# A change to a kernel

A Trainium2 kernel in raw Bass. Each change is traced through the code before it is run; then its result is given, and at the end why.

## The inputs

From the reference program:

~~~python
D_MODEL = 1024
BATCH = 1
SEQ = 512
DEPTH = 1
CHUNK = 64
RET_HEADS = 4
RET_QK_DIM = 256
RET_V_DIM = 256
RET_QK = RET_HEADS * RET_QK_DIM
RET_V = RET_HEADS * RET_V_DIM
POOL_WINDOWS = (2, 4, 8, 16)
POOL_GROUPS = 4
POOL_GROUP_DIM = 256
POOL_WIDTH = POOL_GROUPS * POOL_GROUP_DIM
N_BRANCH = 2
IN_WIDTH = 2 * RET_QK + 2 * RET_V + POOL_WIDTH + N_BRANCH * D_MODEL
D_FF = 2816
ROPE_BASE = 10000.0
NORM_EPS = 1e-6
FFN_RES_WEIGHT = 0.5
D_MIX = D_MODEL
D_CONV = D_MIX // 2
CONV_GROUPS = 8
CONV_GROUP_DIM = D_CONV // CONV_GROUPS
CONV_WIDTH = 3
GDN_HEADS = 4
GDN_HEAD_DIM = (D_MIX - D_CONV) // GDN_HEADS
GDN_WIDTH = GDN_HEADS * GDN_HEAD_DIM
GDN_CONV_WIDTH = 4
GDN_CHUNK = 64
D_IN_PROJ = 3 * D_CONV + 4 * GDN_WIDTH + 2 * GDN_HEADS
_drawn_inputs = setup_inputs
def setup_inputs(seed=0):
    out = dict(first_inputs(seed))
    for name, value in second_inputs(seed + 1).items():
        if name != "x":
            out[name + "_2"] = value
    return out
def setup_inputs(seed=0):
    import zlib
    import numpy as np
    out = dict(_drawn_inputs(seed))
    spreads = {}
    factors = {'norm_ffn1': 3.792,
     'norm_mix': 2.679,
     'gate_bias': 8.0,
     'pool_scale': 4.948,
     'norm_ffn2': 5.662,
     'gdn_dt_bias_2': 64.0,
     'gdn_out_norm_2': 3.844,
     'ffn2_norm_2': 3.477,
     'gdn_A_log_2': 8.0}
    for name, (base, spread) in spreads.items():
        noise = np.random.default_rng([zlib.crc32(name.encode()), seed]).standard_normal(out[name].shape)
        drawn = base * np.exp(spread * noise) if base else spread * noise
        out[name] = __import__('jax').numpy.asarray(drawn.astype(out[name].dtype))
    for name, factor in factors.items():
        out[name] = (out[name] * factor).astype(out[name].dtype)
    return out
~~~

## The kernel

This version passes the check below. Parts that the changes do not touch are left out, as marked.

~~~python
from contextlib import ExitStack
import numpy as np
import concourse.bass as bass
from concourse import mybir
F32 = mybir.dt.float32
F32R = mybir.dt.float32r
ALU = mybir.AluOpType
ACT = mybir.ActivationFunctionType
P = 128
S = 512
D = 1024
KD = D // P
FF = 2816
KF = FF // P
EPS = 1e-6
NT = S // P
HEADS = 4
DK = 256
# ... lines 19 to 21 left out
SLOTS = 4
LIMIT = 211968
LEAD = 2
TILES = 8
# ... lines 26 to 29 left out
FIRST, NB = {}, 0
# ... lines 31 to 33 left out
OUT0, _n = {}, 0
for _name, _count in PHASES:
    OUT0[_name] = _n
# ... lines 37 to 103 left out
RING = {job: int(bank) for job, bank in zip([job for job in PE_ORDER if job[0] in BANKED and job not in
                                             [("ab", (part,)) for part in range(1, 4)]], BANKS)}
VEC = {}
NV = 0
for _name, _n2 in [("norm_ffn1", 8), ("norm_mix", 8), ("gate_bias", 16), ("pool_scale", 8), ("norm_ffn2", 8),
                   ("norm_final", 8), ("ffn1_norm_2", 8), ("mix_norm_2", 8), ("conv_short_w_2", 12),
                   ("conv_out_norm_2", 4), ("gdn_conv_w_2", 48), ("gdn_out_norm_2", 1), ("ffn2_norm_2", 8),
                   ("final_norm_2", 8), ("A_log", 4), ("dt_bias", 4), ("w_ab", 64)]:
    VEC[_name] = NV
    NV += _n2
C_ONES, C_IDENT, C_EPS, C_ONE, C_EDGE = 0, 128, 256, 257, 258
NC0 = C_EDGE + 4 * PADP
C_COS, C_SIN, C_DECAY = 0, S, 2 * S
NC1 = 6 * S
C_TRI, C_STRICT, C_LEVEL = 0, 128, 256
# ... lines 119 to 124 stand in the diff
        def sbuf_at(name, offset, shape, dt=F32):
            with ExitStack() as c:
                if offset:
                    c.enter_context(nc.sbuf_tensor(name + "_below", [P, offset // 4], F32))
                t = c.enter_context(nc.sbuf_tensor(name, [P] + list(shape), dt))
            size = 4 * int(np.prod(shape))
            top[0] = max(top[0], offset + size)
            return t, offset + (size + 31) // 32 * 32
        def sem(name):
            return ctx.enter_context(nc.semaphore(name))
# ... lines 135 to 138 left out
        w_raw, _ = sbuf_at("w_raw", at, [SLOTS, TILES * P])
        w_lo, at = sbuf_at("w_lo", at, [SLOTS, TILES * P], F32R)
        w_hi, at = sbuf_at("w_hi", at, [SLOTS, TILES * P], F32R)
        square, at = sbuf_at("square", at, [2, S])
        sumsq, at = sbuf_at("sumsq", at, [S])
        ident_r, at = sbuf_at("ident_r", at, [P], F32R)
        root, at = sbuf_at("root", at, [8])
        inv, at = sbuf_at("inv", at, [8])
        rstd, at = sbuf_at("rstd", at, [S])
# ... lines 148 to 152 left out
        hid_hi, a = sbuf_at("hid_hi", arena, [KF, S], F32R)
        hid_lo, a = sbuf_at("hid_lo", a, [KF, S], F32R)
# ... lines 155 to 162 left out
        pooled_hi, half = sbuf_at("pooled_hi", arena, [KD, S], F32R)
        pooled_lo, b = sbuf_at("pooled_lo", half, [KD, S], F32R)
        merged1, half = sbuf_at("merged1", arena, [KD, S])
# ... lines 166 to 209 left out
        acc = [ctx.enter_context(nc.psum_tensor(f"acc{i}", [P, S], F32)) for i in range(4)]
        sums = ctx.enter_context(nc.psum_tensor("sums", [P, S], F32))
        mixb = [ctx.enter_context(nc.psum_tensor(f"mixb{i}", [P, S], F32)) for i in range(3)]
        ones, ident = cst[:, C_ONES:C_ONES + P], cst[:, C_IDENT:C_IDENT + P]
        eps, one = cst[:, C_EPS:C_EPS + 1], cst[:, C_ONE:C_ONE + 1]
        def vcol(name, j, n=1):
            return vec[:, VEC[name] + j:VEC[name] + j + n]
# ... lines 217 to 236 left out
        loaded = [sem(f"loaded{i}") for i in range(SLOTS)]
        hi_split = sem("hi_split")
        lo_split = sem("lo_split")
        block_done = sem("block_done")
        drained = sem("drained")
        sq_done = sem("sq_done")
        sq_summed = sem("sq_summed")
# ... lines 244 to 247 left out
        summed = sem("summed")
        rooted = sem("rooted")
# ... lines 250 to 258 left out
        hid_done = sem("hid_done")
# ... lines 260 to 277 left out
        weighted = sem("weighted")
        av_done = sem("av_done")
        ret_copied = sem("ret_copied")
        ret_normed = sem("ret_normed")
        ret_gated = sem("ret_gated")
        merged_sum = sem("merged_sum")
# ... lines 284 to 289 stand in the diff
        ab_copied = sem("ab_copied")
        ab_ready = sem("ab_ready")
        ab_act = sem("ab_act")
        g_cum = sem("g_cum")
        conv_done = sem("conv_done")
        conv_sig = sem("conv_sig")
# ... lines 296 to 351 left out
        def counter(engine, semaphore):
            count = [0]
            def step(instruction):
                count[0] += 1
                instruction.then_inc(semaphore, 1)
                engine.wait_ge(semaphore, count[0])
# ... lines 358 to 368 stand in the diff
                ("ffn2_norm_2", "mix2_out", 1.0), (None, "ffn3_out", 0.5)]
        FFN_NORM = [0, 2, 3, 5]
        block = ctx.enter_context(nc.Block())
        @block.sync
        def _(sp):
            sp.dma_start(vec[:, :], vectors).then_inc(tables_loaded, 16)
            sp.dma_start(w_raw[:, 0, :], weights[0]).then_inc(loaded[0], 16)
            for i in range(4):
                sp.dma_start(h[:, 2 * i:2 * i + 2, :], x_t[:, 2 * i:2 * i + 2, :]).then_inc(x_loaded[i], 16)
            for i in range(1, 4):
                sp.dma_start(w_raw[:, i, :], weights[i]).then_inc(loaded[i], 16)
                if i == 1:
                    sp.dma_start(cst[:, :], const0).then_inc(cst_loaded, 16)
            with sp.Fori(1, NB // SLOTS) as turn:
# ... lines 383 to 392 stand in the diff
                w = slice(j * P, (j + 1) * P)
                pe.matmul(bank, w_hi[:, slot, w], hi, start=start, stop=False)
                pe.matmul(bank, w_hi[:, slot, w], lo, start=False, stop=False)
                return pe.matmul(bank, w_lo[:, slot, w], hi, start=False, stop=stop)
            def take_block(n):
                pe.wait_ge(lo_split, n + 1)
            def take_bank(a):
                if a >= 4:
                    pe.wait_ge(drained, a - 3)
            def dense(n, a, hi, lo, middle=None, tiles=None):
                take_block(n)
                take_bank(a)
                for k in range(KD):
                    if tiles:
                        pe.wait_ge(tiles, k + 1)
                    last = product(n % SLOTS, k, acc[a % 4][:, :], hi[:, k, :], lo[:, k, :], k == 0, k == KD - 1)
                    if k == 3 and middle:
                        middle()
                last.then_inc(block_done, 1)
            def norm_sum(name, sources, wait, value):
                pe.wait_ge(wait, value)
                if SUM[name]:
                    pe.wait_ge(rooted, SUM[name])
                for i, source in enumerate(sources):
                    last = pe.matmul(sums[:, :], ones, source, start=i == 0, stop=i == len(sources) - 1)
                last.then_inc(summed, 1)
            def token_sums(name):
                pe.wait_ge(rooted, SUM[name])
                for t in range(NT):
                    last = pe.matmul(sums[:, t:t + 1], sumsq[:, t * P:(t + 1) * P], ones[:, 0:1], start=True, stop=True)
                last.then_inc(summed, 1)
            def ffn(f):
                first, out0 = FIRST[f"ffn{f}_in"], OUT0[f"ffn{f}_in"]
                r = FFN_NORM[f]
                for k in range(KD):
                    pe.wait_ge(x_done, KD * r + k + 1)
                    if k == 0:
                        take_block(first)
                        take_bank(out0)
                    last = product(0, k, acc[0][:, :], x_hi[:, k, :], x_lo[:, k, :], k == 0, k == KD - 1)
                last.then_inc(block_done, 1)
                if f:
                    norm_sum(f"norm{r}", [sumsq[:, :]], sq_summed, KD * (r + 1))
                dense(first + 1, out0 + 1, x_hi, x_lo)
                if f == 0:
                    pe.wait_ge(cst_loaded, 16)
                    pe.wait_ge(odd_summed, KD // 2)
                    norm_sum("norm0", [sumsq[:, :], sumsq2[:, :]], sq_summed, KD)
                if f == 2:
                    norm_sum("norm3b", [sumsq2[:, :]], sq2_summed, KD)
                dense(first + 2, out0 + 2, x_hi, x_lo)
                dense(first + 3, out0 + 3, x_hi, x_lo)
                with pe.Fori(1, 2 * KF // SLOTS) as i:
                    for b in range(SLOTS):
                        pe.wait_ge(lo_split, SLOTS * i + (first + b + 1))
                        pe.wait_ge(drained, SLOTS * i + (out0 + b - 3))
                        for k in range(KD):
# ... lines 450 to 467 stand in the diff
                    if kind == "gate":
                        if phase == "ret_up" and m == 0:
                            tail = f"ret{HEADS - 1}"
                            dense(first, out0, x_hi, x_lo, middle=lambda: norm_sum(
                                tail, [square[:, 0, :], square[:, 1, :]], ret_copied, 2 * HEADS))
                        else:
                            dense(first + j, out0 + j, x_hi, x_lo)
                    else:
                        if m == 0 and phase == "pool_up":
                            pe.wait_ge(drained, OUT0["pool_mix"] + 8)
                        dense(first + j, out0 + j, hi, lo, tiles=mix_done if m == 0 and phase == "ret_up" else None)
            emptied = {}
            ring = [acc[2], acc[3]] + mixb
            def take(job, semaphore, value):
# ... lines 482 to 484 left out
                elif at < 2:
                    pe.wait_ge(drained, OUT0["gdn"])
                emptied[at] = (semaphore, value)
                return ring[at]
            def piece(i):
                j, k = i // KD, i % KD
                n, a = FIRST["gdn"], OUT0["gdn"]
# ... lines 492 to 506 left out
                if k == KD - 1:
                    last.then_inc(block_done, 1)
# ... lines 509 to 514 left out
            def ab(part):
# ... lines 516 to 519 left out
                pe.wait_ge(x_done, KD * 4 + 2 * part + 2)
# ... lines 521 to 530 left out
            def cum(i):
# ... lines 532 to 535 left out
                pe.matmul(bank[:, 16:32], ones, sm("g"), start=True, stop=True).then_inc(ab_done, 1)
            def k_sum(hd):
                if hd == 0:
                    pe.wait_ge(rooted, SUM["tok4"] + 1)
                pe.wait_ge(l2_sq, hd + 1)
                for t in range(NT):
                    col = HEADS * t + hd
# ... lines 543 to 545 left out
            def q_sum(hd):
# ... lines 547 to 549 left out
                for t in range(NT):
                    col = 16 + HEADS * t + hd
# ... lines 552 to 676 left out
            def conv_spread(i):
                bank = take(("cspread", (i,)), c_normed, i + 1)
                pe.wait_ge(inverted, i + 1)
                for t in range(NT):
                    for g in range(2):
                        half = slice(64 * g, 64 * g + 64)
# ... lines 683 to 705 left out
            def values(half):
                n, a = FIRST[("v", "v2")[half]], OUT0[("v", "v2")[half]]
                for part in range(4):
# ... lines 709 to 721 left out
                    last.then_inc(block_done, 1)
# ... lines 723 to 727 left out
            for g in range(4):
# ... lines 729 to 735 left out
                last.then_inc(block_done, 1)
            gated_mix("pool_up", mix_hi, mix_lo)
            n, a = FIRST["heads"], OUT0["heads"]
            for hd in range(HEADS):
# ... lines 740 to 762 left out
                for e in range(2):
# ... lines 764 to 767 left out
                    col = hd * DK + e * P
# ... lines 769 to 775 left out
            for m, ks in [(0, range(KD - 1)), (1, range(KD - 1)), (0, range(KD - 1, KD)),
# ... lines 777 to 780 left out
                for k in ks:
                    if m == 0:
                        pe.wait_ge(merged_done, k + 1)
                    last = product((n + m) % SLOTS, k, acc[(a + m) % 4][:, :], merged_hi[:, k, :], merged_lo[:, k, :],
                                   k == 0, k == KD - 1)
                if ks[-1] == KD - 1:
                    last.then_inc(block_done, 1)
# ... lines 788 to 791 left out
            n, a = FIRST["mix2_out"], OUT0["mix2_out"]
            for m in range(KD):
# ... lines 794 to 799 left out
                else:
                    take_bank(a + m)
                for i in range(HEADS):
                    if m == 0:
                        pe.wait_ge(o_split, NT)
                    last = product((n + m // 2) % SLOTS, 4 * (m % 2) + i, acc[(a + m) % 4][:, :], gdn_hi[:, i, :],
# ... lines 806 to 812 stand in the diff
                if n < NB:
                    slot = n % SLOTS
                    act.wait_ge(loaded[slot], 16 * (n // SLOTS + 1))
                    act.activation(w_hi[:, slot, :], w_raw[:, slot, :], ACT.Copy).then_inc(hi_split, 1)
            def split_in_loop(b, turn):
                slot = b % SLOTS
                act.wait_ge(loaded[slot], 16 * turn + 16 * (b // SLOTS + 1))
                act.activation(w_hi[:, slot, :], w_raw[:, slot, :], ACT.Copy).then_inc(hi_split, 1)
            def residual(r, m):
                gain, phase, _ = NORM[r]
                act.wait_ge(drained, OUT0[phase] + m + 1)
                i = KD * r + m
                if i >= 2:
                    act.wait_ge(sq_summed, i - 1)
                act.activation(square[:, m % 2, :], h[:, m, :], ACT.Square).then_inc(sq_done, 1)
                if r == 3:
                    act.wait_ge(chained, m + 1)
                    if m >= 2:
                        act.wait_ge(sq2_summed, m - 1)
# ... lines 832 to 837 stand in the diff
            def ffn(f):
                first, out0 = FIRST[f"ffn{f}_in"], OUT0[f"ffn{f}_in"]
                def half_pair(b, i, turn, u):
                    if isinstance(i, int):
                        split(first + SLOTS * i + b + LEAD)
                    else:
                        split_in_loop(b + LEAD, turn)
                def turn_of(i):
                    q0 = 2 * i
                    turn = i + first // SLOTS
                    for u in range(2):
                        half_pair(2 * u, i, turn, u)
                        act.wait_ge(drained, 2 * q0 + (out0 + 2 * u + 1))
                        act.activation(f_sig[:, u, :], f_gate[:, u, :], ACT.Sigmoid).then_inc(f_sig_done, 1)
                        half_pair(2 * u + 1, i, turn, u)
                        act.wait_ge(drained, 2 * q0 + (out0 + 2 * u + 2))
                        act.activation(hid_hi[:, q0 + u, :], f_hid[:, u, :], ACT.Copy).then_inc(hid_hi_done, 1)
                r = FFN_NORM[f]
                split(first + LEAD)
                take_root(f"norm{r}", 1.0 / D, r_one[:, :] if f == 2 else rstd[:, :])
                split(first + 1 + LEAD)
                if f == 2:
                    act.wait_ge(h_chain, 1)
                    act.activation(rstd[:, :], rstd[:, :], ACT.Sqrt, scale=1.0 / D, bias=eps).then_inc(rooted, 1)
                split(first + 2 + LEAD)
                for u in range(2):
                    act.wait_ge(drained, out0 + 2 * u + 1)
                    act.activation(f_sig[:, u, :], f_gate[:, u, :], ACT.Sigmoid).then_inc(f_sig_done, 1)
                    if u:
                        split(first + 2 * u + 1 + LEAD)
                    act.wait_ge(drained, out0 + 2 * u + 2)
                    act.activation(hid_hi[:, u, :], f_hid[:, u, :], ACT.Copy).then_inc(hid_hi_done, 1)
                with act.Fori(1, 2 * KF // SLOTS) as i:
                    turn_of(i)
                first, r = FIRST[f"ffn{f}_out"], [1, 3, 4, 6][f]
# ... lines 873 to 879 stand in the diff
                for j, (kind, m) in enumerate(GATED):
                    split(first + j + LEAD)
                    if kind == "gate":
                        if phase == "ret_up" and m == 0:
                            ret_tail_root(HEADS - 1)
                        act.wait_ge(drained, out0 + j + 1)
                        act.activation(m_sig[:, m % 2, :], m_tmp[:, m % 2, :], ACT.Sigmoid,
                                       bias=vcol("gate_bias", KD * branch + m)).then_inc(m_sig_done, 1)
                        if phase == "ret_up" and m == 0:
                            ret_tail_split(HEADS - 1)
                    elif phase == "ret_up":
                        act.wait_ge(merged_sum, m + 1)
                        act.activation(merged_hi[:, m, :], merged1[:, m, :], ACT.Copy).then_inc(merged_hi_done, 1)
            def ret_tail_root(hd):
                take_root(f"ret{hd}", 1.0 / DK, sumsq[:, :])
            def ret_tail_split(hd):
                for e in range(2):
                    act.wait_ge(ret_gated, 2 * hd + e + 1)
                    act.activation(mix_hi[:, 2 * hd + e, :], r_raw[:, e, :], ACT.Copy).then_inc(mix_hi_done, 1)
            split(0)
            act.wait_ge(tables_loaded, 16)
            for m in range(KD):
                act.wait_ge(x_loaded[m // 2], 16)
                act.activation(x_hi[:, m, :], h[:, m, :], ACT.Copy, scale=vcol("norm_ffn1", m)).then_inc(x_hi_done, 1)
            split(1)
            for m in range(0, KD, 2):
                if m >= 4:
                    act.wait_ge(sq_summed, m - 2)
                act.activation(square[:, m // 2 % 2, :], h[:, m, :], ACT.Square).then_inc(sq_done, 2)
                if m >= 4:
                    act.wait_ge(odd_summed, m // 2 - 1)
                act.activation(square2[:, m // 2 % 2, :], h[:, m + 1, :], ACT.Square).then_inc(odd_done, 1)
            act.wait_ge(cst_loaded, 16)
            act.activation(ident_r[:, :], ident, ACT.Copy).then_inc(ident_done, 1)
            ffn(0)
            n, a = FIRST["pool_in"], OUT0["pool_in"]
            def pooled_split(j):
                act.wait_ge(pool_out_done, j + 1)
                act.activation(pooled_hi[:, j, :], p_out[:, j % 2, :], ACT.Copy).then_inc(pooled_hi_done, 1)
# ... lines 919 to 927 left out
            for g in range(4):
                split(n + g + LEAD)
                act.wait_ge(block_done, n + g + 1)
                for m in range(2):
                    j = 2 * g + m
                    act.activation(mix_hi[:, j, :], acc[(a + j) % 4][:, :], ACT.Copy,
                                   scale=vcol("pool_scale", j)).then_inc(mix_hi_done, 1)
            gated_mix("pool_up", 0)
            n, a = FIRST["heads"], OUT0["heads"]
            for hd in range(HEADS):
# ... lines 938 to 950 left out
                for e in range(2):
# ... lines 952 to 956 left out
                    act.activation(square[:, e, :], bank[:, :], ACT.Square).then_inc(ret_copied, 1)
# ... lines 958 to 975 left out
            def ab_copy(i):
                act.wait_ge(ab_done, 1)
                act.activation(c_gate[0:8, 0, :], ring[RING["ab", (0,)]][0:8, :], ACT.Copy).then_inc(ab_copied, 1)
# ... lines 979 to 995 left out
            def sigmoid(s):
# ... lines 997 to 1003 left out
                else:
                    act.wait_ge(conv_done, CONV.index(name) + 1)
                    source = c_acc[:, CONV.index(name) % 2, :]
                act.activation(c_sig[:, s % 2, :], source, ACT.Sigmoid).then_inc(conv_sig, 1)
            def square_k(hd):
# ... lines 1009 to 1011 left out
                act.activation(square[:, hd % 2, :], k_t[:, hd, :], ACT.Square).then_inc(l2_sq, 1)
            def square_q(hd):
                act.wait_ge(l2_summed, HEADS + hd - 1)
                act.wait_ge(silu_done, SILU_OF[f"q{hd}"] + 1)
                act.activation(square[:, hd % 2, :], q_t[:, hd, :], ACT.Square).then_inc(l2_sq, 1)
            def key_root(i):
                act.wait_ge(l2_summed, HEADS)
                act.activation(sm("nk"), sums[:, 0:16], ACT.Sqrt, bias=eps).then_inc(k_rooted, 1)
            def key_copy(hd):
                act.wait_ge(k_turned, hd + 1)
                act.activation(k_tk[:, :, hd, :], bank_of("turnk", hd)[:, 0:NT - 1, :], ACT.Copy).then_inc(k_copied, 1)
# ... lines 1023 to 1025 left out
            def lower_copy(c):
                act.wait_ge(l_turned, c + 1)
                act.activation(chunk(lower_t, c), bank_of("turnl", c), ACT.Copy).then_inc(lt_copied, 1)
            def x_copy(c, k):
                act.wait_ge(x_turned[c], k + 1)
                act.activation(chunk(lower_x, c), bank_of("turnx", c, k), ACT.Copy).then_inc(x_copied[c], 1)
            def new_copy(c):
                act.wait_ge(vn_done, c + 1)
                act.activation(v_tk[:, c, :, :], bank_of("vn", c), ACT.Copy).then_inc(vn_copied, 1)
            def query_scale(c):
# ... lines 1036 to 1038 left out
                for hd in range(HEADS):
                    last = act.activation(chunk(lower_x, c)[:, hd, :], bank[:, hd, :], ACT.Copy,
                                          scale=sm("e_cum")[:, 4 * c + hd:4 * c + hd + 1])
# ... lines 1042 to 1048 left out
            def out_root(c):
                act.wait_ge(om_done, c + 1)
                m = sm("msq")[:, 4 * c:4 * c + 4]
                act.activation(m, m, ACT.Sqrt).then_inc(o_rooted, 1)
            def out_hi(c):
                act.wait_ge(o_gated, c + 1)
                act.activation(chunk(gdn_hi, c), chunk(z_t, c), ACT.Copy).then_inc(o_hi, 1)
            def conv_square(i):
                act.wait_ge(l2_summed, min(2 * HEADS, 2 * HEADS - 1 + i))
                if i >= 2:
                    act.wait_ge(summed, SUM[f"conv{i - 2}"] + 1)
                act.wait_ge(drained, a + BLOCKS.index(f"b{i}") + 1)
                act.activation(square[:, i % 2, :], c_y[:, i % 2, :], ACT.Square).then_inc(c_sq, 1)
            def conv_root(i):
                act.wait_ge(c_mean, i + 1)
                act.activation(root[:, 0:8], root[:, 0:8], ACT.Sqrt).then_inc(rooted, 1)
            def first_tap(ci):
                name = CONV[ci]
                act.wait_ge(drained, a + BLOCKS.index(name) + 1)
                if ci >= 2:
                    act.wait_ge(silu_done, SILU_OF[CONV[ci - 2]] + 1)
                act.activation(c_acc[:, ci % 2, :], c_raw[:, ci % 2, 1:1 + S], ACT.Copy,
                               scale=vcol("gdn_conv_w_2", HEADS * "qkv".index(name[0]) + int(name[1]))).then_inc(tap_done, 1)
            def conv_first_tap(i):
                act.wait_ge(drained, a + BLOCKS.index(f"h{i}") + 1)
                act.wait_ge(silu_done, max(ALL_OF[kind] for kind in "kqv"))
                if i >= 2:
                    act.wait_ge(drained, a + BLOCKS.index(f"b{i - 2}") + 1)
                act.activation(c_acc[:, i % 2, :], c_raw[:, i % 2, 2:2 + S], ACT.Copy,
                               scale=vcol("conv_short_w_2", i)).then_inc(c_tap_done, 1)
            def conv_hi(i):
# ... lines 1080 to 1083 left out
                act.activation(final_hi[:, i, :], c_y[:, i % 2, :], ACT.Copy).then_inc(c_hi, 1)
# ... lines 1085 to 1092 left out
            n, a = FIRST["mix2_out"], OUT0["mix2_out"]
            for m in range(KD):
                i = KD * 5 + m
                act.wait_ge(drained, a + m + 1)
                act.activation(x_hi[:, m, :], h[:, m, :], ACT.Copy, scale=vcol("ffn2_norm_2", m)).then_inc(x_hi_done, 1)
                act.wait_ge(sq_summed, i - 1)
                act.activation(square[:, m % 2, :], h[:, m, :], ACT.Square).then_inc(sq_done, 1)
# ... lines 1100 to 1106 stand in the diff
            def split(n):
                if n < NB:
                    slot = n % SLOTS
                    dve.wait_ge(hi_split, n + 1)
                    dve.tensor_tensor(w_lo[:, slot, :], w_raw[:, slot, :], w_hi[:, slot, :].bitcast(F32),
                                      ALU.subtract).then_inc(lo_split, 1)
            def residual(r, m):
                gain, phase, scale = NORM[r]
                if phase:
                    a = OUT0[phase] + m
                    first = FIRST[phase]
                    dve.wait_ge(block_done, first + (3 * m + 3 if phase.startswith("ffn") else m + 1))
                    if r == 4 and m == 0:
                        dve.wait_ge(h_final, KD)
                    dve.scalar_tensor_tensor(h[:, m, :], acc[a % 4][:, :], scale, h[:, m, :], ALU.mult,
                                             ALU.add).then_inc(drained, 1)
                if r == 3:
                    dve.wait_ge(sq_done, KD * r + m + 1)
                    dve.tensor_scalar(h[:, m, :], h[:, m, :], vcol("norm_final", m), None,
                                      ALU.mult).then_inc(chained, 1)
                if gain:
# ... lines 1128 to 1133 stand in the diff
                dve.wait_ge(normed, WIDE[name] + 1)
            def token_inverse(name):
                dve.wait_ge(rooted, SUM[name] + 1)
                step(dve.reciprocal(rtok[:, 0:4], root[:, 0:4]))
            def ffn(f):
                first, out0 = FIRST[f"ffn{f}_in"], OUT0[f"ffn{f}_in"]
# ... lines 1140 to 1142 left out
                invert_root(f"norm{r}", r_one[:, :] if f == 2 else rstd[:, :])
                if f == 2:
                    dve.wait_ge(summed, SUM["norm3b"] + 1)
                    step(dve.tensor_tensor(rstd[:, :], sums[:, :], r_one[:, :], ALU.mult))
                    dve.tensor_tensor(rstd[:, :], rstd[:, :], r_one[:, :], ALU.mult).then_inc(h_chain, 1)
                    invert_root("norm3b", rstd[:, :])
                    step(dve.tensor_tensor(rstd[:, :], rstd[:, :], r_one[:, :], ALU.mult))
                for u in range(2):
                    dve.wait_ge(block_done, first + 2 * u + 1)
                    dve.tensor_tensor(f_gate[:, u, :], acc[2 * u][:, :], rstd[:, :], ALU.mult).then_inc(drained, 1)
                    split(first + u + 2 + LEAD)
                    dve.wait_ge(block_done, first + 2 * u + 2)
                    dve.wait_ge(f_mul_done, KF * f + u + 1)
                    dve.tensor_tensor(f_hid[:, u, :], acc[2 * u + 1][:, :], f_mul[:, u, :],
                                      ALU.mult).then_inc(drained, 1)
                with dve.Fori(1, 2 * KF // SLOTS) as i:
                    for u in range(2):
                        for b in (2 * u, 2 * u + 1):
                            slot = (b + LEAD) % SLOTS
                            dve.wait_ge(hi_split, SLOTS * i + (first + b + LEAD + 1))
                            dve.tensor_tensor(w_lo[:, slot, :], w_raw[:, slot, :], w_hi[:, slot, :].bitcast(F32),
                                              ALU.subtract).then_inc(lo_split, 1)
                            dve.wait_ge(block_done, SLOTS * i + (first + b + 1))
                            if b % 2 == 0:
                                dve.tensor_tensor(f_gate[:, u, :], acc[b][:, :], rstd[:, :],
                                                  ALU.mult).then_inc(drained, 1)
                            else:
                                dve.wait_ge(f_mul_done, 2 * i + (KF * f + u + 1))
                                dve.tensor_tensor(f_hid[:, u, :], acc[b][:, :], f_mul[:, u, :],
                                                  ALU.mult).then_inc(drained, 1)
                first, r = FIRST[f"ffn{f}_out"], [1, 3, 4, 6][f]
# ... lines 1174 to 1180 stand in the diff
                    split(first + j + LEAD)
                    if phase == "ret_up" and j == 0:
                        ret_tail_inverse(HEADS - 1)
                    dve.wait_ge(block_done, first + j + 1)
                    bank = acc[(out0 + j) % 4][:, :]
                    if kind == "gate":
# ... lines 1187 to 1190 left out
                        dve.tensor_tensor(m_tmp[:, m % 2, :], bank, rstd[:, :], ALU.mult).then_inc(drained, 1)
# ... lines 1192 to 1198 left out
                    else:
                        dve.tensor_tensor(m_tmp[:, m % 2, :], bank, m_sig[:, m % 2, :], ALU.mult).then_inc(drained, 1)
                        dve.wait_ge(drained, out0 + j + 1)
                        dve.tensor_tensor(merged1[:, m, :], merged1[:, m, :], m_tmp[:, m % 2, :],
                                          ALU.add).then_inc(merged_sum, 1)
# ... lines 1204 to 1208 left out
            def ret_tail_norm(hd):
                for e in range(2):
                    dve.tensor_tensor(r_raw[:, e, :], r_raw[:, e, :], sumsq[:, :], ALU.mult).then_inc(ret_normed, 1)
# ... lines 1212 to 1222 left out
            for i in range(KD // 2):
# ... lines 1224 to 1226 left out
                else:
                    dve.wait_ge(odd_summed, i)
                    dve.tensor_tensor(sumsq2[:, :], sumsq2[:, :], square2[:, i % 2, :], ALU.add).then_inc(odd_summed, 1)
# ... lines 1230 to 1235 left out
            for b in range(16):
                half, j = b // 8, 4 * (b // 8) + b % 4
# ... lines 1238 to 1245 left out
                if b % 8 < 4:
                    dve.wait_ge(block_done, n + b + 1)
# ... lines 1248 to 1251 left out
                elif b % 4 == 3:
                    dve.wait_ge(block_done, n + b + 1)
# ... lines 1254 to 1376 left out
            def evacuate(j):
# ... lines 1378 to 1380 left out
                bank, scale = acc[j % 2][:, :], rstd[:, :]
# ... lines 1382 to 1388 left out
                elif kind == "c":
                    dve.wait_ge(ab_done, 2)
                    out, scale = c_gate[:, u, :], rstd2[:, :]
                elif kind == "h":
# ... lines 1393 to 1396 left out
                    out, scale = c_raw[:, u, 4:], c_gate[:, u, :]
                else:
# ... lines 1399 to 1403 left out
                    out, scale = c_y[:, u, :], c_acc[:, u, :]
# ... lines 1405 to 1456 left out
                dve.tensor_tensor(chunk(level_mp, c), bank_of("first", c, i), over_heads(C_LEVEL + (i + 1) * P),
                                  ALU.mult).then_inc(p_copied[c], 1)
# ... lines 1459 to 1463 left out
            def value_scale(hd):
# ... lines 1465 to 1467 left out
                scale = ch("beta_n")[:, :, hd].unsqueeze(2).to_broadcast([P, NT, W2])
# ... lines 1469 to 1488 left out
            def out_add(c):
# ... lines 1490 to 1493 left out
                else:
                    dve.wait_ge(oq_done, c)
                    dve.wait_ge(r_done, c)
                    dve.tensor_tensor(chunk(level_mp, c), bank_of("av", c), chunk(lower_x, c), ALU.add).then_inc(o_done, 1)
            def out_mean(c):
# ... lines 1499 to 1501 left out
                dve.scalar_tensor_tensor(m, m, 1.0 / W2, sm("e_q")[:, 4 * c:4 * c + 4], ALU.mult,
                                         ALU.add).then_inc(om_done, 1)
# ... lines 1504 to 1528 left out
            def conv_mean(i):
                dve.wait_ge(summed, SUM[f"conv{i}"] + 1)
                if i:
                    dve.wait_ge(inverted, i)
                dve.scalar_tensor_tensor(root[:, 0:8].rearrange("p (t g) -> p t g", t=NT),
                                         sums[:, 0:8].rearrange("p (t g) -> p t g", t=NT), 1.0 / 64,
                                         sm("e_conv")[:, 0:4].unsqueeze(2).to_broadcast([P, NT, 2]), ALU.mult,
                                         ALU.add).then_inc(c_mean, 1)
            def conv_inverse(i):
                dve.wait_ge(rooted, SUM[f"conv{i}"] + 1)
                if i:
                    dve.wait_ge(spread, i)
                dve.reciprocal(inv[:, 0:8], root[:, 0:8]).then_inc(inverted, 1)
# ... lines 1542 to 1560 left out
            n, a = FIRST["mix2_out"], OUT0["mix2_out"]
            def mixed_lo(m):
                dve.wait_ge(x_hi_done, KD * 5 + m + 1)
                dve.scalar_tensor_tensor(x_lo[:, m, :], h[:, m, :], vcol("ffn2_norm_2", m), x_hi[:, m, :].bitcast(F32),
                                         ALU.mult, ALU.subtract).then_inc(x_done, 1)
            for m in range(KD):
                if m % 2 == 0:
                    dve.wait_ge(half_done, 4 + m // 2 + 1)
                else:
                    dve.wait_ge(block_done, n + m // 2 + 1)
                dve.tensor_tensor(h[:, m, :], acc[(a + m) % 4][:, :], h[:, m, :], ALU.add).then_inc(drained, 1)
                if m:
                    mixed_lo(m - 1)
                if m % 2 and m < KD - 1:
                    split(n + m // 2 + LEAD)
# ... lines 1576 to 1585 stand in the diff
            def add_square(r, m):
                i = KD * r + m
# ... lines 1588 to 1594 stand in the diff
                    pool.tensor_tensor(sumsq[:, :], sumsq[:, :], square[:, m % 2, :], ALU.add).then_inc(sq_summed, 1)
                if r == 3:
                    pool.wait_ge(sq2_done, m + 1)
                    if m == 0:
                        pool.tensor_copy(sumsq2[:, :], square2[:, 0, :]).then_inc(sq2_summed, 1)
                    else:
                        pool.wait_ge(sq2_summed, m)
                        pool.tensor_tensor(sumsq2[:, :], sumsq2[:, :], square2[:, m % 2, :],
                                           ALU.add).then_inc(sq2_summed, 1)
            def ffn(f):
                out0 = OUT0[f"ffn{f}_in"]
                with pool.Fori(0, KF // 2) as i:
                    for u in range(2):
                        q = 2 * i + (KF * f + u)
                        pool.wait_ge(f_sig_done, q + 1)
                        pool.tensor_tensor(f_mul[:, u, :], f_gate[:, u, :], f_sig[:, u, :], ALU.mult).then_inc(f_step, 1)
                        pool.wait_ge(f_step, q + 1)
                        pool.tensor_tensor(f_mul[:, u, :], f_mul[:, u, :], rstd[:, :], ALU.mult).then_inc(f_mul_done, 1)
                        pool.wait_ge(hid_hi_done, q + 1)
                        pool.tensor_tensor(hid_lo[:, 2 * i + u, :], f_hid[:, u, :], hid_hi[:, 2 * i + u, :].bitcast(F32),
                                           ALU.subtract).then_inc(hid_done, 1)
                if f == 2:
# ... lines 1617 to 1624 stand in the diff
                    pool.tensor_copy(sumsq[:, :], square[:, 0, :]).then_inc(sq_summed, 2)
                else:
                    pool.wait_ge(sq_summed, 2 * i)
                    pool.tensor_tensor(sumsq[:, :], sumsq[:, :], square[:, i % 2, :], ALU.add).then_inc(sq_summed, 2)
            ffn(0)
            pool.memset(p_raw[:, :, 0:PADP], 0.0)
            pool.memset(p_sum[:, :, 0:PADP], 0.0).then_inc(zeroed, 1)
            pool.wait_ge(summed, SUM["norm1"] + 1)
            pool.dma_start(k1c[:, :], const1).then_inc(k1_loaded, 16)
            pool.wait_ge(zeroed, 1)
            for j in range(8):
                g, u = j // 2, j % 2
                pool.wait_ge(drained, OUT0[("pool_in", "pool_in2")[j // 4]] + j % 4 + 1)
                src, width, to = p_raw[:, u, :], 1, 0
                while width < POOL[g]:
                    step(pool.tensor_tensor(p_sum[:, to, PADP:], src[:, PADP:], src[:, PADP - width:PADP + S - width],
                                            ALU.add))
# ... lines 1642 to 1654 left out
            for hd in range(HEADS):
                o = a + 6 * hd
                for pair in range(2):
# ... lines 1658 to 1660 left out
                    pool.tensor_tensor(qk[:, 2 * pair + 1, :], rot[:, 2, :], rot[:, 3, :], ALU.add).then_inc(rotated, 1)
# ... lines 1662 to 1672 left out
            pool.wait_ge(summed, SUM["norm4"] + 1)
# ... lines 1674 to 1732 left out
    for half in range(2):
# ... lines 1734 to 1749 left out
def _constants():
# ... lines 1751 to 1755 left out
    half = P
# ... lines 1757 to 1787 left out
~~~

## The check

Each version is built for the chip and then run in the instruction-level simulator with its race detector on. The run must end, and the outputs must be finite and agree with the reference within bounds. A version can fail by a data race, a semaphore race, a deadlock, NaN or inf, wrong values, a read of memory that it has not written, or a refusal by the build. The simulator fills memory that was never written with NaN and refuses most reads of bytes that still belong to an earlier tile.

## Change 1, to the kernel above

~~~diff
--- before.py
+++ after.py
@@ -119,6 +119,9 @@
 LEVELS = 7
 C_GROUP = C_LEVEL + LEVELS * P
 NC2 = C_GROUP + 2
+DVE_LAST = [0, 1, 2, 3, 4, 7]
+POOL_LAST = [5, 6]
+LAST_ORDER = [0, 1, 2, 5, 3, 4, 6, 7]
 def build(nc, weights, x_t, vectors, const0, const1, const2, out):
     with ExitStack() as ctx:
         top = [0]
@@ -284,6 +287,17 @@
         merged_hi_done = sem("merged_hi_done")
         merged_done = sem("merged_done")
         y_ready = sem("y_ready")
+        y_ready2 = sem("y_ready2")
+        y_scaled = sem("y_scaled")
+        tail_done = sem("tail_done")
+        tail_h = sem("tail_h")
+        tail_sq = sem("tail_sq")
+        tail_summed = sem("tail_summed")
+        tail_root = sem("tail_root")
+        tail_inv = sem("tail_inv")
+        tail_spread = sem("tail_spread")
+        tail_spread2 = sem("tail_spread2")
+        tail_copied = sem("tail_copied")
         stored = sem("stored")
         ab_done = sem("ab_done")
         wab_done = sem("wab_done")
@@ -358,11 +372,11 @@
             return step
         SUM = {}
         for name in (["norm0", "norm1", "tok1"] + [f"ret{i}" for i in range(HEADS)] + ["norm2", "norm3", "norm3b",
-                     "norm4", "tok4"] + [f"conv{i}" for i in range(4)] + ["norm5", "norm6"]):
+                     "norm4", "tok4"] + [f"conv{i}" for i in range(4)] + ["norm5"]):
             SUM[name] = len(SUM)
         WIDE = {}
         for name in (["norm0", "norm1"] + [f"ret{i}" for i in range(HEADS)] + ["norm2", "norm3", "norm3b", "norm4",
-                     "norm5", "norm6"]):
+                     "norm5"]):
             WIDE[name] = len(WIDE)
         NORM = [("norm_ffn1", None, None), ("norm_mix", "ffn0_out", 0.5), ("norm_ffn2", "mix_out", 1.0),
                 ("ffn1_norm_2", "ffn1_out", 0.5), ("mix_norm_2", "ffn2_out", 0.5),
@@ -383,10 +397,15 @@
                 for slot in range(SLOTS):
                     sp.wait_ge(block_done, SLOTS * turn + (slot - SLOTS + 1))
                     sp.dma_start(w_raw[:, slot, :], weights[SLOTS * turn + slot]).then_inc(loaded[slot], 16)
-            for m in range(KD):
-                sp.wait_ge(y_ready, m + 1)
-                sp.dma_start(out[:, m, :], h[:, m, :]).then_inc(stored, 16)
-            sp.wait_ge(stored, 16 * KD)
+            for t in range(2):
+                half = slice(t * S // 2, (t + 1) * S // 2)
+                for i, m in enumerate(LAST_ORDER):
+                    if m in POOL_LAST:
+                        sp.wait_ge(y_ready2, len(POOL_LAST) * t + POOL_LAST.index(m) + 1)
+                    else:
+                        sp.wait_ge(y_ready, len(DVE_LAST) * t + DVE_LAST.index(m) + 1)
+                    sp.dma_start(out[:, m, half], h[:, m, half]).then_inc(stored, 16)
+            sp.wait_ge(stored, 2 * 16 * KD)
         @block.tensor
         def _(pe):
             def product(slot, j, bank, hi, lo, start, stop):
@@ -450,18 +469,63 @@
                             last = product(b, k, acc[b][:, :], x_hi[:, k, :], x_lo[:, k, :], k == 0, k == KD - 1)
                         last.then_inc(block_done, 1)
                 first, out0 = FIRST[f"ffn{f}_out"], OUT0[f"ffn{f}_out"]
-                with pe.Fori(0, KD // 4) as i:
-                    for m in range(4):
-                        pe.wait_ge(drained, 4 * i + (out0 + m - 3))
-                        for part in range(3):
-                            b = 3 * m + part
-                            pe.wait_ge(lo_split, 12 * i + (first + b + 1))
-                            upto = min(KF, TILES * (part + 1))
-                            pe.wait_ge(hid_done, KF * f + upto)
-                            for k in range(TILES * part, upto):
-                                last = product(b % SLOTS, k - TILES * part, acc[m][:, :], hid_hi[:, k, :],
-                                               hid_lo[:, k, :], k == 0, k == KF - 1)
-                            last.then_inc(block_done, 1)
+                def out_tile(i, m):
+                    pe.wait_ge(drained, 4 * i + (out0 + m - 3))
+                    for part in range(3):
+                        b = 3 * m + part
+                        pe.wait_ge(lo_split, 12 * i + (first + b + 1))
+                        upto = min(KF, TILES * (part + 1))
+                        pe.wait_ge(hid_done, KF * f + upto)
+                        for k in range(TILES * part, upto):
+                            last = product(b % SLOTS, k - TILES * part, acc[m][:, :], hid_hi[:, k, :],
+                                           hid_lo[:, k, :], k == 0, k == KF - 1)
+                        last.then_inc(block_done, 1)
+                if f < 3:
+                    with pe.Fori(0, KD // 4) as i:
+                        for m in range(4):
+                            out_tile(i, m)
+                else:
+                    for m in range(KD - 1):
+                        out_tile(m // 4, m % 4)
+                    last_tile(first + 3 * (KD - 1), out0 + KD - 1)
+            def last_sum(t):
+                if t == 0:
+                    pe.wait_ge(rooted, SUM["norm5"] + 1)
+                    pe.wait_ge(sq_summed, 7 * KD - 1)
+                else:
+                    pe.wait_ge(tail_root, t)
+                pe.wait_ge(tail_sq, t + 1)
+                for i in (2 * t, 2 * t + 1):
+                    tokens = slice(i * P, (i + 1) * P)
+                    pe.matmul(sums[:, i:i + 1], sumsq[:, tokens], ones[:, 0:1], start=True, stop=False)
+                    last = pe.matmul(sums[:, i:i + 1], square[:, 1, tokens], ones[:, 0:1], start=False, stop=True)
+                last.then_inc(tail_summed, 1)
+            def last_spread(t):
+                pe.wait_ge(tail_inv, t + 1)
+                for bank, done in ((mixb[t], tail_spread), (mixb[2], tail_spread2)):
+                    for i in range(2):
+                        col = 2 * t + i
+                        last = pe.matmul(bank[:, i * P:(i + 1) * P], inv[:, col:col + 1].to_broadcast([P, P]), ident,
+                                         start=True, stop=True)
+                    last.then_inc(done, 1)
+            def last_tile(n, a):
+                for t in range(2):
+                    half = slice(t * S // 2, (t + 1) * S // 2)
+                    take_bank(a + t)
+                    for k in range(KF):
+                        part = k // TILES
+                        if t == 0 and k % TILES == 0:
+                            pe.wait_ge(lo_split, n + part + 1)
+                            pe.wait_ge(hid_done, KF * 4)
+                        last = product((n + part) % SLOTS, k % TILES, acc[(a + t) % 4][:, half], hid_hi[:, k, half],
+                                       hid_lo[:, k, half], k == 0, k == KF - 1)
+                        if t == 1 and k == 9:
+                            last_sum(0)
+                        if t == 1 and k == 18:
+                            last_spread(0)
+                    last.then_inc(tail_done, 1)
+                last_sum(1)
+                last_spread(1)
             def gated_mix(phase, hi, lo):
                 first, out0 = FIRST[phase], OUT0[phase]
                 for j, (kind, m) in enumerate(GATED):
@@ -806,7 +870,6 @@
                                    gdn_lo[:, i, :], i == 0, i == HEADS - 1)
                 last.then_inc(block_done if m % 2 else half_done, 1)
             ffn(3)
-            norm_sum("norm6", [sumsq[:, :]], sq_summed, 7 * KD)
         @block.scalar
         def _(act):
             def split(n):
@@ -832,6 +895,21 @@
                     act.activation(square2[:, m % 2, :], h[:, m, :], ACT.Square).then_inc(sq2_done, 1)
                 if gain:
                     act.activation(x_hi[:, m, :], h[:, m, :], ACT.Copy, scale=vcol(gain, m)).then_inc(x_hi_done, 1)
+                if r == 6:
+                    act.activation(h[:, m, :], h[:, m, :], ACT.Copy, scale=vcol("final_norm_2", m)).then_inc(y_scaled, 1)
+            def last_tile():
+                m = KD - 1
+                act.wait_ge(sq_summed, 7 * KD - 2)
+                for t in range(2):
+                    half = slice(t * S // 2, (t + 1) * S // 2)
+                    act.wait_ge(tail_h, t + 1)
+                    act.activation(square[:, 1, half], h[:, m, half], ACT.Square).then_inc(tail_sq, 1)
+                    act.activation(h[:, m, half], h[:, m, half], ACT.Copy, scale=vcol("final_norm_2", m)).then_inc(y_scaled, 1)
+                    act.wait_ge(tail_summed, t + 1)
+                    act.activation(root[:, 2 * t:2 * t + 2], sums[:, 2 * t:2 * t + 2], ACT.Sqrt, scale=1.0 / D,
+                                   bias=eps).then_inc(tail_root, 1)
+                    act.wait_ge(tail_spread2, t + 1)
+                    act.activation(rstd[:, half], mixb[2][:, 0:S // 2], ACT.Copy).then_inc(tail_copied, 1)
             def take_root(name, scale, out):
                 act.wait_ge(summed, SUM[name] + 1)
                 act.activation(out, sums[:, 0:out.shape[-1]], ACT.Sqrt, scale=scale, bias=eps).then_inc(rooted, 1)
@@ -873,7 +951,10 @@
                 for m in range(KD):
                     for part in range(3):
                         split(first + 3 * m + part + LEAD)
-                    residual(r, m)
+                    if r == 6 and m == KD - 1:
+                        last_tile()
+                    else:
+                        residual(r, m)
             def gated_mix(phase, sig0):
                 first, out0 = FIRST[phase], OUT0[phase]
                 branch = 0 if phase == "ret_up" else 1
@@ -1100,7 +1181,6 @@
                 if m % 2:
                     split(n + m // 2 + LEAD)
             ffn(3)
-            take_root("norm6", 1.0 / D, rstd[:, :])
         @block.vector
         def _(dve):
             step = counter(dve, dve_step)
@@ -1128,6 +1208,29 @@
                     dve.wait_ge(x_hi_done, KD * [0, 1, 2, 3, 4, 5][r] + m + 1)
                     dve.scalar_tensor_tensor(x_lo[:, m, :], h[:, m, :], vcol(gain, m), x_hi[:, m, :].bitcast(F32),
                                              ALU.mult, ALU.subtract).then_inc(x_done, 1)
+            def last_tile():
+                m, a = KD - 1, OUT0["ffn3_out"] + KD - 1
+                def evacuate_half(t):
+                    half = slice(t * S // 2, (t + 1) * S // 2)
+                    dve.wait_ge(tail_done, t + 1)
+                    dve.scalar_tensor_tensor(h[:, m, half], acc[(a + t) % 4][:, half], 0.5, h[:, m, half], ALU.mult,
+                                             ALU.add).then_inc(tail_h, 1)
+                def inverse(t):
+                    dve.wait_ge(tail_root, t + 1)
+                    dve.reciprocal(inv[:, 2 * t:2 * t + 2], root[:, 2 * t:2 * t + 2]).then_inc(tail_inv, 1)
+                def scaled(t, tiles):
+                    half = slice(t * S // 2, (t + 1) * S // 2)
+                    dve.wait_ge(tail_spread, t + 1)
+                    for i in tiles:
+                        dve.wait_ge(y_scaled, i + 1 if i < m else KD + t)
+                        dve.tensor_tensor(h[:, i, half], mixb[t][:, 0:S // 2], h[:, i, half], ALU.mult).then_inc(y_ready, 1)
+                evacuate_half(0)
+                inverse(0)
+                scaled(0, DVE_LAST[:4])
+                evacuate_half(1)
+                scaled(0, DVE_LAST[4:])
+                inverse(1)
+                scaled(1, DVE_LAST)
             def invert_root(name, r):
                 dve.wait_ge(rooted, SUM[name] + 1)
                 dve.reciprocal(r, r).then_inc(normed, 1)
@@ -1174,7 +1277,10 @@
                 for m in range(KD):
                     for part in range(3):
                         split(first + 3 * m + part + LEAD)
-                    residual(r, m)
+                    if r == 6 and m == KD - 1:
+                        last_tile()
+                    else:
+                        residual(r, m)
             def gated_mix(phase, sig0):
                 first, out0 = FIRST[phase], OUT0[phase]
                 for j, (kind, m) in enumerate(GATED):
@@ -1576,10 +1682,6 @@
             mixed_lo(KD - 1)
             split(n + 3 + LEAD)
             ffn(3)
-            invert_root("norm6", rstd[:, :])
-            for m in range(KD):
-                dve.scalar_tensor_tensor(h[:, m, :], h[:, m, :], vcol("final_norm_2", m), rstd[:, :], ALU.mult,
-                                         ALU.mult).then_inc(y_ready, 1)
         @block.gpsimd
         def _(pool):
             step = counter(pool, pool_step)
@@ -1588,7 +1690,7 @@
                 pool.wait_ge(sq_done, i + 1)
                 if m == 0:
                     if r:
-                        pool.wait_ge(summed, SUM[f"norm{r}"])
+                        pool.wait_ge(summed, SUM[f"norm{r}"] if r < 6 else len(SUM))
                     pool.tensor_copy(sumsq[:, :], square[:, 0, :]).then_inc(sq_summed, 1)
                 else:
                     pool.wait_ge(sq_summed, i)
@@ -1617,8 +1719,15 @@
                     for m in range(KD):
                         pool.tensor_tensor(h[:, m, :], h[:, m, :], r_one[:, :], ALU.mult).then_inc(h_final, 1)
                 r = [1, 3, 4, 6][f]
-                for m in range(KD):
+                for m in range(KD if f < 3 else KD - 1):
                     add_square(r, m)
+                if f == 3:
+                    for t in range(2):
+                        half = slice(t * S // 2, (t + 1) * S // 2)
+                        pool.wait_ge(tail_copied, t + 1)
+                        for m in POOL_LAST:
+                            pool.wait_ge(y_scaled, m + 1)
+                            pool.tensor_tensor(h[:, m, half], h[:, m, half], rstd[:, half], ALU.mult).then_inc(y_ready2, 1)
             for i in range(KD // 2):
                 pool.wait_ge(sq_done, 2 * i + 2)
                 if i == 0:
~~~

### Trace

1. The hunks, in order.
 - Constants: `DVE_LAST` has 6 tiles, `POOL_LAST` has 5 and 6, and `LAST_ORDER` gives the store order.
 - Eleven semaphores are added.
 - `norm6` leaves `SUM` and `WIDE`.
 - SP stores 16 half tiles.
 - PE: `ffn(3)` output is unrolled for 7 tiles, then `last_tile`, `last_sum` and `last_spread` use acc, `sums` and `mixb`. The final `norm_sum` goes.
 - ACT: `h` is scaled in place for r = 6, `last_tile` is added and `take_root("norm6")` goes.
 - DVE: `last_tile` replaces residual(6, 7) and the closing loop.
 - Pool: the `summed` wait, 7 squares, and multiplies for tiles 5 and 6.

2. Sum indices. `SUM` now holds norm0, norm1, tok1, four ret, norm2, norm3, norm3b, norm4, tok4, four conv and norm5: 17 names, so norm5 = 16. Pool at r = 6 waits for `len(SUM)` = 17, the value of norm5's completed sum. PE waits `rooted` for 16 + 1 = 17. Both equal the old index of norm6.

3. Unrolled PE tiles. `out_tile(m // 4, m % 4)` runs m = 0 (i=0, m=0), m = 3 (b = 9, 10, 11) and m = 6 (i=1, m=2, b = 6, 7, 8, waits of 12 + first + b + 1). These are the old loop's numbers. The last tile has n = first + 21. The old loop used `b % SLOTS`, so first is a multiple of 4, and the slots are 1, 2, 3, as b = 9, 10, 11 gave. `hid_done` 4 * 22 = 88 is the old 66 + 22.

4. Does the missing `block_done` from the last three blocks starve a waiter? The count ends at NB - 3. SP's largest wait is at turn NB/4 - 1, slot 3: NB - 4 + 3 - 4 + 1 = NB - 4. DVE residual(6, 6) waits for first + 21 = NB - 3, which tile 6 supplies. Splits with n at or above NB are skipped on both engines. Nothing starves.

5. Accumulator banks. With out0 a multiple of 4, a = out0 + 7 gives acc[3] columns 0:256, then acc[0] columns 256:512. `take_bank(a)` waits drained out0 + 4 (tile 3 out of acc[3]), and `take_bank(a + 1)` waits out0 + 5 (tile 4 out of acc[0]). DVE evacuates acc[3] while PE writes acc[0], so no bank is shared. DVE evacuates acc[0] after `tail_done` 2, on the last of 22 k. Start at k = 0 clears bits only in that bank. Drained ends at out0 + 7, and the act residual that wanted out0 + 8 is replaced.

6. Squares. Pool's tile 5 takes `sq_summed` to 54 and tile 6 to 55. ACT overwrites square[:, 1] only after `sq_summed` 7*8-2 = 54, so Pool has finished tile 5's copy there. PE waits for 55 before reading `sumsq`, and for `tail_sq` t + 1 before reading the matching half of square. ACT's t = 1 write touches the other 256 columns. The sum is seven tiles from `sumsq` plus the eighth from square.

7. `sums` bank. For each column, sumsq goes with start=True and square with start=False, stop=True. The next column's start clears bits over the bank but not data; the Trainium skill's page on PSUM says that only bits are cleared. Column 0 is already complete, so nothing is lost. Does ACT's read of columns 0:2 collide with PE's t = 1 writes? `pe.wait_ge(tail_root, t)` with t = 1 closes it. For t = 0 the `rooted` 17 wait follows norm5's read.

8. Root and inverse. ACT writes root[:, 0:2], then root[:, 2:4]. DVE waits `tail_root` 1, then 2, and writes inv. PE waits `tail_inv`. The conv users of root and inv precede norm5, and `tail_h` follows them through the ffn chain. The matmul with inv broadcast over M and `ident` gives out[m, n] = inv[n], the needed row in all partitions. Token blocks 2t and 2t + 1 land at columns 0:128 and 128:256, the columns read.

9. `mixb` banks. t = 0 writes mixb[0] and mixb[2]; t = 1 writes mixb[1] and mixb[2]. Could PE overwrite mixb[2] while ACT copies it for t = 0? PE needs `tail_inv` 2, from DVE after `tail_root` 2, from ACT's second Sqrt, which stands after the t = 0 Copy on ACT. The Trainium skill's TensorE page gives ACT a strict FIFO, so that read precedes. DVE reads mixb[0] in `scaled(0, DVE_LAST[4:])` while PE writes mixb[1] and mixb[2]: different banks. Pool reads only SBUF, and DVE has one PSUM operand.

10. In-place scaling of `h`. For m = 0..6, ACT waits drained, squares the unscaled tile, then writes h times gain. The Copy reads DVE's data, not ACT's, and it reads and overwrites exactly the view of `h` that the Square read. `y_scaled` reaches 7, then 8 and 9 for the halves of tile 7. DVE waits i + 1 for i < 7 and 8 + t for tile 7. Pool waits 6 and 7. No other reader wants the unscaled tile.

11. `rstd` is rewritten by ACT while ffn3 once used it. Pool's readers end before its r = 6 squares, whose `sq_summed` ACT has seen at 54. DVE's readers precede the drained counts that ACT waited for. Pool waits `tail_copied` t + 1 before each half.

12. Deadlock, followed by hand.
 - PE finishes t = 0, `tail_done` 1.
 - DVE evacuates, ACT squares, and PE at k = 9 sums.
 - ACT roots, DVE inverts, and PE at k = 18 spreads.
 - ACT copies, and DVE scales four tiles.
 - PE ends t = 1; DVE evacuates, and ACT squares (`tail_sq` 2).
 - PE sums after `tail_root` 1. ACT roots, DVE finishes tiles 4 and 7 and inverts, and PE spreads.
 
 No cycle appears. `last` inside the two helper functions is local, so `tail_done` sits on k = 21.

13. Stores. DVE order is 0, 1, 2, 3, then 4, 7 for t = 0, and all six for t = 1. SP waits 6t + index + 1, matching it. Pool gives 1, 2 and then 3, 4, as SP asks. Each semaphore has one incrementing engine. `stored` ends at 2 * 16 * 8 = 256 with all 16 stores counted. A store reads one half while engines write the other.

14. Eleven more semaphores count against the 256 on the core, of which some are reserved. Part of the declarations is left out, so the total cannot be formed. No SBUF or PSUM tensor is added.

15. No fault was found. The riskiest access is PE's second write of mixb[2] against ACT's copy, closed by `pe.wait_ge(tail_inv, t + 1)` through ACT's second `tail_root`. The forecast is a pass, with a small reserve for left-out lines.

Verdict before the run: it passes the check (chance of passing: 88 in 100).

### Result

The version passed the check. It also gave the right result on a Trainium2 chip.

## Why change 1 passed

A near version failed with a data race:

~~~text
PsumBankConflict: PSUM bank conflict (core 0): DVE READ(acc3) and the earlier PE WRITE(acc3) both use PSUM bank 3, partitions 0-31, and nothing orders them: the earlier instruction is PE instruction #9849 and engine DVE is only synchronized with PE instructions through #9830.
Prior Instruction I-6877 :  PE Matmult out=[dt.float32@acc3_set+256:[[512, 128], [1, 256]]] in=[dt.float32r@hid_hi_set+3328:[[11264, 128], [1, 256]], dt.float32r@w_hi_set+1792:[[4096, 128], [1, 128]]] start_tensor_calc=False stop_tensor_calc=False tile_size=(128, 128) tile_position=(0, 0) 
[cut]
~~~

From that version to this one (the hunks that bear on the fault; 3 others are left out):

~~~diff
--- before.py
+++ after.py
@@ -500,13 +503,14 @@
             def last_spread(t):
                 pe.wait_ge(tail_inv, t + 1)
-                for i in range(2):
-                    col = 2 * t + i
-                    last = pe.matmul(mixb[t][:, i * P:(i + 1) * P], inv[:, col:col + 1].to_broadcast([P, P]), ident,
-                                     start=True, stop=True)
-                last.then_inc(tail_spread, 1)
+                for bank, done in ((mixb[t], tail_spread), (mixb[2], tail_spread2)):
+                    for i in range(2):
+                        col = 2 * t + i
+                        last = pe.matmul(bank[:, i * P:(i + 1) * P], inv[:, col:col + 1].to_broadcast([P, P]), ident,
+                                         start=True, stop=True)
+                    last.then_inc(done, 1)
             def last_tile(n, a):
-                take_bank(a)
                 for t in range(2):
                     half = slice(t * S // 2, (t + 1) * S // 2)
+                    take_bank(a + t)
                     for k in range(KF):
                         part = k // TILES
@@ -514,5 +518,5 @@
                             pe.wait_ge(lo_split, n + part + 1)
                             pe.wait_ge(hid_done, KF * 4)
-                        last = product((n + part) % SLOTS, k % TILES, acc[a % 4][:, half], hid_hi[:, k, half],
+                        last = product((n + part) % SLOTS, k % TILES, acc[(a + t) % 4][:, half], hid_hi[:, k, half],
                                        hid_lo[:, k, half], k == 0, k == KF - 1)
                         if t == 1 and k == 9:
@@ -1210,5 +1214,5 @@
                     half = slice(t * S // 2, (t + 1) * S // 2)
                     dve.wait_ge(tail_done, t + 1)
-                    dve.scalar_tensor_tensor(h[:, m, half], acc[a % 4][:, half], 0.5, h[:, m, half], ALU.mult,
+                    dve.scalar_tensor_tensor(h[:, m, half], acc[(a + t) % 4][:, half], 0.5, h[:, m, half], ALU.mult,
                                              ALU.add).then_inc(tail_h, 1)
                 def inverse(t):
~~~

The easiest place to break was the split of the last output tile. DVE evacuates half 0 while PE already streams half 1. Here `acc[(a + t) % 4]` puts half 0 in acc[3] and half 1 in acc[0], and `take_bank(a + t)` waits until tile 4 has left acc[0].

The near version used `acc[a % 4]` for both halves, so column ranges differed but the bank did not. Its message fits exactly. The write at acc3+256 reads hid_hi+3328 = 6*512+256, so it is k = 6 of half 1. With three matmuls per k, 9830 + 18 + 1 = 9849. DVE was ordered only through #9830, the end of half 0, by `tail_done`.

The deciding rule is that two engines may not use one bank and quadrant unordered, even at disjoint columns. The message shows it, and the Trainium skill's PSUM page states it.

The version that passed also separates one more pair: mixb[2] gives ACT its own bank beside DVE's. Failures there are not run. ACT's copy of mixb[2] precedes its second Sqrt, which PE reaches through `tail_inv`.

The trace in hindsight. The forecast was right. Step 5 decided it: acc[3] and acc[0] hold the two halves, which is the near version's fault removed. Steps 7 and 9 close the `sums` and `mixb` pairs. One sentence of step 9 is false: DVE does not read mixb[0] while PE writes mixb[1] and mixb[2]. PE's second spread waits for `tail_inv` 2, which comes from `inverse(1)`, and that stands after `scaled(0, DVE_LAST[4:])` on DVE, as step 12 has it. The order is stronger than step 9 says, so its conclusion holds. Recounted: norm5 is index 16, `sq_summed` reaches 55, `block_done` ends at NB - 3, `y_scaled` at 9 and `stored` at 256. Step 14 rests on left-out declarations for the semaphore total; the successful build and chip run settle that doubt. Step 8 takes the earlier conv users of `root` and `inv` as finished, with parts of that code left out; the passing race check agrees.

To carry over. When an output tile is split so that one engine evacuates a half while PE computes the next, check that the halves lie in different PSUM banks, not just different columns, and that the second bank's previous tile has been drained.
